# A change to a kernel

A Trainium2 kernel in Tile. Each change is traced through the code before it is run; then its result is given, and at the end why.

## The inputs

From the reference program:

~~~python
D_MODEL = 1024
BATCH = 1
SEQ = 2048
DEPTH = 1
CHUNK = 64
N_MEM = 256
D_MIX = D_MODEL
D_RNN = D_MIX // 2
D_ATT = D_MIX - D_RNN
N_RNN_BLOCKS = 8
RNN_BLOCK = D_RNN // N_RNN_BLOCKS
CONV_WIDTH = 4
RG_LRU_C = 8.0
N_ATT_HEADS = 8
ATT_HEAD_DIM = D_ATT // N_ATT_HEADS
LEFT_CHUNKS = 8
BAND = (LEFT_CHUNKS + 1) * CHUNK
REL_CLIP = 128
N_XHEADS = 4
XHEAD_DIM = D_MODEL // N_XHEADS
N_GROUPS = 4
EXPERTS_PER_GROUP = 8
N_EXPERTS = N_GROUPS * EXPERTS_PER_GROUP
TOP_K = 2
D_EXPERT = D_MODEL // 2
MOE_BLOCK = 128
D_IN_PROJ = 2 * D_RNN + 3 * D_ATT
EPS = 1e-6
NEG_INF = -1e30
kernel_name = 'hymba_style_streaming_hybrid_block'
~~~

The reference program's inputs, by name, type and shape:

~~~text
x: float32 [1, 2048, 1024]
mem: float32 [1, 256, 1024]
ln1_w: float32 [1, 1024]
w_in: float32 [1, 1024, 2560]
conv_w: float32 [1, 4, 512]
conv_b: float32 [1, 512]
rnn_wa: float32 [1, 8, 64, 64]
rnn_ba: float32 [1, 512]
rnn_wx: float32 [1, 8, 64, 64]
rnn_bx: float32 [1, 512]
rnn_lambda: float32 [1, 512]
rel_bias: float32 [1, 8, 257]
gn_rnn_w: float32 [1, 512]
gn_att_w: float32 [1, 512]
w_out: float32 [1, 1024, 1024]
ln2_w: float32 [1, 1024]
mem_norm_w: float32 [1024]
xq_w: float32 [1, 1024, 1024]
xk_w: float32 [1, 1024, 1024]
xv_w: float32 [1, 1024, 1024]
xo_w: float32 [1, 1024, 1024]
ln3_w: float32 [1, 1024]
router_group_w: float32 [1, 1024, 4]
router_group_b: float32 [1, 4]
router_expert_w: float32 [1, 4, 1024, 8]
router_expert_b: float32 [1, 4, 8]
expert_gate_w: float32 [1, 32, 1024, 512]
expert_up_w: float32 [1, 32, 1024, 512]
expert_down_w: float32 [1, 32, 512, 1024]
final_norm_w: float32 [1024]
~~~

## The kernel

This version passes the check below. Parts that the changes do not touch are left out, as marked.

~~~python
from contextlib import ExitStack
import numpy as np
import concourse.bass as bass
import concourse.tile as tile
from concourse import mybir
from concourse.bass import ds, MemoryType
from concourse.masks import make_identity
F32 = mybir.dt.float32
F32R = mybir.dt.float32r
BF16 = mybir.dt.bfloat16
I32 = mybir.dt.int32
U32 = mybir.dt.uint32
# ... lines 13 to 15 left out
ET = mybir.EngineType
PSUM = MemoryType.PSUM
DRAM = MemoryType.DRAM
P = 128
S = 2048
D = 1024
KC = D // P
TB = 512
NTB = S // TB
NT = S // P
# ... lines 26 to 28 left out
NE = 32
DE = 512
CAP = 2560
# ... lines 32 to 35 left out
PV = dict(ln1=(0, 8), ln2=(8, 8), memw=(16, 8), gn=(24, 8), convw=(32, 16), convb=(48, 4),
          ba=(52, 4), bx=(56, 4), lam=(60, 4), ln3=(64, 8))
NPV = 72
def f32(ap):
    return ap.bitcast(F32)
class K:
    def __init__(self, tc, a, out, dbg=None):
        self.tc, self.nc, self.a, self.out, self.dbg = tc, tc.nc, a, out, dbg or {}
    def mm3(self, ps, lh, ll, rh, rl, start, stop):
        mm = self.nc.tensor.matmul
        mm(ps, lh, rh, start=start, stop=False)
        mm(ps, lh, rl, start=False, stop=False)
        mm(ps, ll, rh, start=False, stop=stop)
# ... lines 49 to 57 left out
    def consts(self, cp, dp):
# ... lines 59 to 74 left out
        self.h3_d = dp.tile([S + P, D], F32, name="h3_d")
        self.acc_d = dp.tile([S + P, D], F32, name="acc_d")
        self.tab_d = dp.tile([NE * CAP, 2], I32, name="tab_d")
        self.lst_d = dp.tile([1, 2 * 64], I32, name="lst_d")
    def col(self, name, i):
        o, _ = PV[name]
# ... lines 81 to 94 left out
    def split_w(self, raw, shape, eng="mix", pool=None, lo=None):
        nc = self.nc
        wt = (pool or self.pw).tile([P, 2] + shape, F32R, name="w_hl", tag="w")
# ... lines 98 to 124 left out
    def make_h(self, t, rbs):
        nc, a = self.nc, self.a
        for k in range(KC):
            xt = self.pt2.tile([P, TB], F32, name="xt", tag="t2")
# ... lines 129 to 135 left out
    def memory_side(self, pm, between):
# ... lines 137 to 140 left out
        def load(nm, m):
            w = self.php.tile([P, KC, P], F32, name="wkv", tag="t4")
            nc.sync.dma_start(out=w, in_=a[nm][m])
            return w
        raw = []
# ... lines 146 to 151 left out
        rows = []
# ... lines 153 to 173 left out
        for nm in ("xk", "xv"):
# ... lines 175 to 177 left out
            for m in range(KC):
                if nm == "xk" and m == 0:
                    raw.pop(0)
                    wt = wt0
                else:
                    w = raw.pop(0) if raw else load(nm, m)
                    wt = [self.split_w(w[:, 4 * q:4 * q + 4], [4, P], pool=self.pmw) for q in range(2)]
# ... lines 185 to 199 left out
    def fold(self, kv):
# ... lines 201 to 204 left out
        def load():
            for nm in ("xqT", "xo"):
                for h in range(4):
                    raw = []
                    for k in range(2):
                        w = self.php.tile([P, D], F32, name="wqo", tag="t4")
                        nc.sync.dma_start(out=w, in_=a[nm][h, :, k])
                        raw.append(w)
                    for n in range(2):
                        yield [self.split_w(w[:, n * TB:(n + 1) * TB], [TB], pool=self.pmw, lo=eng)
                               for w, eng in zip(raw, (nc.vector, nc.gpsimd))]
# ... lines 216 to 222 left out
        nxt = [next(loads)]
# ... lines 224 to 285 left out
    def load_w(self, c, g):
        nc = self.nc
        wt = self.pw.tile([P, 2, KC, P], F32R, name="w_hl", tag="w")
        for q in range(2):
            ks = slice(4 * q, 4 * q + 4)
            w = self.pt2.tile([P, 4, P], F32, name="w_raw", tag="t2")
# ... lines 292 to 313 left out
    def step(self, c, t, st, wts, gh, gl, fill, h):
# ... lines 315 to 318 left out
        def run(g):
            r = None
            for r in self.proj(wts[g], h):
                fill(cnt[0])
                cnt[0] += 1
            return r
# ... lines 325 to 345 left out
        for gi in range(2):
            pg = self.psM.tile([P, TB], F32, name="pg", tag="m")
# ... lines 348 to 397 left out
    def attention(self, c, t, st, bias):
# ... lines 399 to 404 left out
        live = {}
# ... lines 406 to 418 left out
        def scores(hd, j):
# ... lines 420 to 433 left out
            nm = self.sm.tile([P, 1], F32, name="nm")
# ... lines 435 to 441 left out
        def transp(hd, j):
            pr = live.pop((hd, j))
            if j % 2 == 0:
                live["P", hd, j // 2] = self.r2.tile([P, 2, 10, P], F32R, name="PT")
            PT = live["P", hd, j // 2]
# ... lines 447 to 452 left out
            src = ptp[:, 0:n].rearrange("p (b q) -> p b q", q=P)
            nc.scalar.copy(PT[:, 0, s0:s0 + nb], src)
            nc.vector.tensor_sub(PT[:, 1, s0:s0 + nb], src, f32(PT[:, 0, s0:s0 + nb]))
        def out(hd, pr):
            PT = live["P", hd, pr]
            i0 = 4 * t + 2 * pr
            pav = self.psM.tile([P, 2, P], F32, name="pav", tag="m")
            todo = []
            for u in (4, 3, 2, 1, 0, 5):
# ... lines 462 to 465 left out
                for l in range(2):
                    if u == 0:
                        todo.append((pav[:, 0], lh, PT[:, l, 0]))
                    elif u == 5:
                        todo.append((pav[:, 1], lh, PT[:, l, 9]))
                    else:
                        todo.append((pav, lh, PT[:, l, u:u + 5:4]))
            for ii, (o, lh, rh) in enumerate(todo):
                nc.tensor.matmul(o, lh, rh, start=(ii == 0), stop=(ii == len(todo) - 1))
            own = slice(64 * hd, 64 * hd + 64)
            oth = slice(64 - 64 * hd, 128 - 64 * hd)
            tmp = self.r2.tile([P, 2, P], F32, name="avt")
            nc.scalar.copy(tmp[own], pav[oth])
            nc.vector.tensor_add(ya[own, 2 * pr * P:(2 * pr + 2) * P].rearrange("p (b q) -> p b q", q=P), pav[own], tmp[own])
        def done():
            nc.gpsimd.dma_start(out=self.yT[t][:, 4 + c], in_=ya)
            self.acc_sq(1, t, c, ya)
        units = [(hd, j) for hd in range(2) for j in range(4)]
        slots = [[] for _ in range(13)]
        for i, (hd, j) in enumerate(units):
            slots[i].append(lambda hd=hd, j=j: scores(hd, j))
            slots[i + 3].append(lambda hd=hd, j=j: transp(hd, j))
            if j % 2 == 1:
                slots[i + 5].append(lambda hd=hd, j=j: out(hd, j // 2))
        slots[0].append(vprep)
        slots[12].append(done)
        return slots
    def acc_sq(self, grp, t, c, y):
        nc = self.nc
        d = self.q2_d[grp][t]
        sq = self.pt2.tile([P, TB], F32, name="sq", tag="t2")
        nc.gpsimd.tensor_tensor(sq, y, y, op=ALU.mult)
        if c > 0:
            pq = self.pt2.tile([P, TB], F32, name="sqp", tag="t2")
            nc.sync.dma_start(out=pq, in_=d)
            nc.gpsimd.tensor_tensor(sq, sq, pq, op=ALU.add)
        nc.gpsimd.dma_start(out=d, in_=sq)
    def wout_load(self, k):
        nc = self.nc
        w = self.php.tile([P, D], F32, name="wo_raw", tag="t4")
        nc.sync.dma_start(out=w, in_=self.a["w_out"][:, k])
        if k < 5:
            wt = self.pw.tile([P, 2, D], F32R, name="w_hl", tag="w")
            nc.scalar.copy(wt[:, 0], w)
            nc.gpsimd.tensor_tensor(wt[:, 1], w, f32(wt[:, 0]), op=ALU.subtract)
            self.wo.append((wt[:, 0], wt[:, 1]))
        else:
            th = self.php.tile([P, D], F32R, name="wo_h", tag="t4")
            tl = self.php.tile([P, D], F32R, name="wo_l", tag="t4")
            nc.scalar.copy(th, w)
            nc.vector.tensor_sub(tl, w, f32(th))
            self.wo.append((th, tl))
    def mix_load(self, ht):
        nc = self.nc
        t, hf = divmod(ht, 2)
        cs = slice(256 * hf, 256 * hf + 256)
        q = self.pt2.tile([P, 2, 256], F32, name="q2l", tag="t2")
        ys = []
        for grp in range(2):
            nc.sync.dma_start(out=q[:, grp], in_=self.q2_d[grp][t][:, cs])
            yt = self.php.tile([P, 4, 256], F32, name="yt", tag="t4")
            nc.sync.dma_start(out=yt, in_=self.yT[t][:, 4 * grp:4 * grp + 4, cs])
            ys.append(yt)
# ... lines 529 to 532 left out
        return ys, self.rstd(self.sm, pss, 512, 4, "r1")
    def mix(self, ld):
        nc = self.nc
        ys, r = ld
# ... lines 537 to 541 left out
        for g in range(KC):
            y = ys[g // 4][:, g % 4]
            nc.vector.scalar_tensor_tensor(y, y, self.col("gn", g), rv[:, g // 4], op0=ALU.mult, op1=ALU.mult)
            m = self.pt2.tile([P, 2, 256], F32R, name="mix", tag="t2")
            nc.scalar.copy(m[:, 0], y)
            nc.vector.tensor_sub(m[:, 1], y, f32(m[:, 0]))
            out.append(m)
        return out
    def out_tile(self, it, mx, fill=None):
        nc = self.nc
        i = it % 2
        xr = self.php.tile([P, D], F32, name="xrow", tag="t4")
        nc.sync.dma_start(out=xr, in_=self.a["x"][it * P:(it + 1) * P])
        tok = slice(i * P, (i + 1) * P)
        ss = self.sm.tile([P, 2], F32, name="ss1")
        for n in range(2):
            cs = slice(n * TB, (n + 1) * TB)
            if fill is None:
# ... lines 560 to 562 left out
            o = pool.tile([P, TB], F32, name="po", tag=tag)
            for k in range(KC):
                self.mm3(o, mx[k][:, 0, tok], mx[k][:, 1, tok], self.wo[k][0][:, cs], self.wo[k][1][:, cs],
                         k == 0, k == KC - 1)
                if fill is not None and k % 4 == 3:
                    fill()
            nc.vector.tensor_add(xr[:, cs], xr[:, cs], o)
            ins = nc.scalar.activation(o, xr[:, cs], AF.Square, accum_out=ss[:, n:n + 1])
# ... lines 571 to 573 left out
    def front(self, ctx2, after_attention):
        nc, tc, a = self.nc, self.tc, self.a
        with ExitStack() as ctx:
            E = ctx.enter_context
            self.sm = E(tc.tile_pool(name="f_sm", bufs=4))
            self.pt2 = E(tc.tile_pool(name="f_t2", bufs=21))
            self.php = E(tc.tile_pool(name="f_t4", bufs=12))
            self.pw = E(tc.tile_pool(name="f_w", bufs=5))
            self.psA = E(tc.tile_pool(name="f_psA", bufs=2, space=PSUM))
            self.psM = E(tc.tile_pool(name="f_psM", bufs=2, space=PSUM))
# ... lines 584 to 589 left out
            self.pmw = mem.enter_context(tc.tile_pool(name="f_memw", bufs=7, side="right"))
            self.psF = mem.enter_context(tc.tile_pool(name="f_psF", bufs=4, space=PSUM))
            wts, pre, mk = [], [], None
            def between(m):
# ... lines 594 to 596 left out
                elif m > 3:
                    pre.append(next(mk))
            kv = self.memory_side(pm, between)
            fold = self.fold(kv)
            slots = [[] for _ in range(20)]
            def first(i):
                for _ in range(6):
                    next(fold, None)
                if i == 5:
                    for _ in fold:
                        pass
                    mem.close()
                    self.psS = E(tc.tile_pool(name="f_psS", bufs=1, space=PSUM))
                    self.psT = E(tc.tile_pool(name="f_psT", bufs=1, space=PSUM))
                    self.r2 = R("r_2", 2)
                    self.r3 = R("r_3", 3)
                    self.r4 = R("r_4", 4)
            slots[:6] = [[lambda i=i: first(i)] for i in range(6)]
# ... lines 615 to 625 left out
            for c in range(NC4):
# ... lines 627 to 630 left out
                for t in range(NTB):
                    h = self.load_h(t) if c else pre + list(mk)
                    if c == 0 and t + 1 < NTB:
# ... lines 634 to 636 left out
                        for i in range(6, 10):
                            slots[i].append(lambda: pre.append(next(mk)))
                    if (c, t) == (1, 1):
                        slots[6].append(self.table_init)
                    if t == 0 and c:
                        slots[2].append(lambda c=c, w=wts: w.append(self.load_w(c, 4)))
                    if t == NTB - 1:
                        for k in range(4):
                            slots[2 + 2 * k].append((lambda k=k: nxt_w.append(self.load_w(c + 1, k))) if c + 1 < NC4
                                                    else (lambda k=k: self.wout_load(k)))
                        slots[5].append((lambda: nxt_g.append(gates(c + 1))) if c + 1 < NC4
                                        else (lambda: lds.append(self.mix_load(0))))
# ... lines 649 to 651 left out
                    self.step(c, t, st, wts, gts[0], gts[1], fill, h)
                    if t == 0:
                        for hd in range(2):
                            bt = self.r2.tile([P, 640], F32, name="bias")
                            nc.sync.dma_start(out=bt, in_=a["band"][2 * c + hd])
                            bias.append(bt)
                    new = self.attention(c, t, st, bias)
                    late = slots[10:]
                    slots = new + [[] for _ in range(10)]
                    for i, l in enumerate(late):
# ... lines 662 to 667 left out
            def fill2():
                if flat:
                    for f in flat.pop(0):
                        f()
            mx = self.mix(lds.pop(0))
# ... lines 673 to 675 left out
            for ht in range(8):
                if ht + 1 < 8:
                    lds.append(self.mix_load(ht + 1))
                for i in range(2):
                    it = 2 * ht + i
                    ins = self.out_tile(it, mx, fill2 if it < 4 else None)
                    if i == 0 and ht + 1 < 8:
                        nxt = self.mix(lds.pop(0))
                    if it == 3:
                        while flat:
# ... lines 686 to 688 left out
                    if it > 3:
                        with tc.issue_after(ins.ins if hasattr(ins, "ins") else ins):
                            next(load_A, None)
                mx = nxt
            for _ in load_A:
                pass
    def route_consts(self, cp):
# ... lines 696 to 700 left out
        nc.gpsimd.iota(self.rowbase, pattern=[[CAP, NE]], base=0, channel_multiplier=0,
# ... lines 702 to 711 left out
        self.run = cp.tile([P, NE], BF16, name="run")
        nc.vector.memset(self.run, 0.0)
# ... lines 714 to 719 left out
    def phase2(self):
        nc, tc, a = self.nc, self.tc, self.a
        with ExitStack() as ctx:
            p1 = ctx.enter_context(tc.tile_pool(name="p2_1", bufs=1, reuse_waits="tile"))
            p2 = ctx.enter_context(tc.tile_pool(name="p2_2", bufs=2, reuse_waits="tile"))
            p4 = ctx.enter_context(tc.tile_pool(name="p2_4", bufs=15, reuse_waits="tile"))
# ... lines 726 to 731 left out
            def load_VO():
                for k in range(KC):
                    vt = p1.tile([P, 2, D], F32R, name=f"vo{k}")
                    nc.sync.dma_start(out=f32(vt[:, 1]), in_=self.VO_d[:, k])
                    VO.append(vt)
            ln3 = p1.tile([P, D], F32, name="ln3")
            nc.sync.dma_start(out=ln3, in_=a["ln3"])
            rs2 = self.rstd(p1, self.ss2, D, NT, "rs2")
            T4 = lambda name, shape, dt=F32: p4.tile([P] + shape, dt, name=name, tag="t4")
            def transp_split(src, hi, lo, qs=(0, 1)):
                for q in qs:
                    pt = psT.tile([P, 4, P], F32, name="pt")
                    for k in range(4):
                        nc.tensor.transpose(pt[:, k], src[:, (4 * q + k) * P:(4 * q + k + 1) * P], self.ident)
                    nc.scalar.copy(hi[:, 4 * q:4 * q + 4], pt)
                    if lo is not None:
# ... lines 748 to 759 left out
            def stage_s(i, s, n):
                xh, xl = s["xT"]
                r = rs2[:, i:i + 1]
                if n == 0:
                    s["pr"] = T4("pr", [4, NMEM])
                    for nm in ("mx", "nm", "ls", "rl"):
                        s[nm] = p2.tile([P, 4], F32, name=nm, tag=nm)
                sc = psC.tile([P, 2, NMEM], F32, name="sc")
                pr = s["pr"]
                mx, nm, ls, rl = (s[n_] for n_ in ("mx", "nm", "ls", "rl"))
                hs = slice(2 * n, 2 * n + 2)
                for k in range(KC):
                    self.mm3(sc, xh[:, k], xl[:, k], At[k][:, 0, hs], At[k][:, 1, hs], k == 0, k == KC - 1)
                nc.vector.tensor_reduce(mx[:, hs], sc, axis=AX.X, op=ALU.max)
                nc.vector.tensor_scalar(nm[:, hs], mx[:, hs], r, -1.0, op0=ALU.mult, op1=ALU.mult)
                for h in range(2 * n, 2 * n + 2):
                    nc.scalar.activation(pr[:, h], sc[:, h % 2], AF.Exp, scale=r, bias=nm[:, h:h + 1],
# ... lines 777 to 785 left out
            def stage_v(i, s):
# ... lines 787 to 790 left out
                for n in range(2):
                    cs = slice(n * TB, (n + 1) * TB)
                    po = psP.tile([P, TB], F32, name="po")
                    for k in range(KC):
                        self.mm3(po, qh[:, k], ql[:, k], VO[k][:, 0, cs], VO[k][:, 1, cs], k == 0, k == KC - 1)
                    nc.vector.tensor_add(x2[:, cs], x1[:, cs], po)
                    nc.scalar.activation(x1[:, cs], x2[:, cs], AF.Square, accum_out=ss[:, n:n + 1])
                    s["x2"] = x2
                    if n == 0:
                        yield
                rows = slice(i * P, (i + 1) * P)
                nc.gpsimd.dma_start(out=self.acc_d[rows], in_=x2)
# ... lines 803 to 805 left out
                if i == NT - 1:
                    yield
                h3 = T4("h3", [D])
                nc.vector.scalar_tensor_tensor(h3, x2, r3, ln3, op0=ALU.mult, op1=ALU.mult)
                (nc.sync if i == NT - 1 else nc.gpsimd).dma_start(out=self.h3_d[rows], in_=h3)
                yield
            def stage_rt(i, s, qs=(0, 1)):
                if 0 in qs:
                    s["xt"] = T4("xt", [KC, P])
                transp_split(s["x2"], s["xt"], None, qs)
            def stage_rl(i, s):
                xt = s["xt"]
                pl = ps1.tile([P, 36], F32, name="pl", tag="ps1")
                for k in range(KC):
                    nc.tensor.matmul(pl, xt[:, k], self.wr[:, k], start=(k == 0), stop=(k == KC - 1))
                self.route(p2, ps1, i, pl, s["r3"])
            S_ = [{} for _ in range(NT + 1)]
# ... lines 823 to 827 left out
            for i in range(NT - 1):
# ... lines 829 to 841 left out
                if i + 2 < NT:
                    stage_t(i + 2, S_[i + 2])
                v = stage_v(i, S_[i])
                next(v)
                if i == NT - 2:
                    stage_p(i + 1, S_[i + 1])
                next(v)
            stage_rt(NT - 2, S_[NT - 2])
            v = stage_v(NT - 1, S_[NT - 1])
            next(v)
            stage_rl(NT - 2, S_[NT - 2])
            self.rstd(p2, self.ss2[:, 0:1], D, 1, "r3")
            stage_rt(NT - 1, S_[NT - 1], (0,))
            next(v)
            stage_rt(NT - 1, S_[NT - 1], (1,))
            stage_rl(NT - 1, S_[NT - 1])
            next(v)
    def route(self, p2, ps1, i, pl, r3):
# ... lines 860 to 862 left out
        nc.vector.scalar_tensor_tensor(lg[:, 0:4], pl[:, 0:4], r3, self.rb36[:, 0:4], op0=ALU.mult, op1=ALU.add)
        nc.vector.scalar_tensor_tensor(lg[:, 8:40], pl[:, 4:36], r3, self.rb36[:, 4:36], op0=ALU.mult, op1=ALU.add)
# ... lines 865 to 870 left out
        ge = p2.tile([P, 4], F32, name="ge")
        gs = p2.tile([P, 1], F32, name="gs")
        nc.scalar.activation(ge, lg[:, 0:4], AF.Exp, bias=ngm, accum_out=gs)
# ... lines 874 to 880 left out
        nc.vector.tensor_tensor(lgm, lg[:, 8:40].rearrange("p (g e) -> p g e", g=4),
                                pen.unsqueeze(2).to_broadcast([P, 4, 8]), op=ALU.add)
# ... lines 883 to 889 left out
        wt = p2.tile([P, 4], F32, name="wt")
        nm1 = p2.tile([P, 1], F32, name="nm1")
        nc.vector.tensor_scalar_mul(nm1, e8[:, 0:1], -1.0)
        nc.scalar.activation(wt[:, 2:3], e8[:, 1:2], AF.Exp, bias=nm1)
        nc.vector.tensor_scalar_add(wt[:, 3:4], wt[:, 2:3], 1.0)
        rw = p2.tile([P, 1], F32, name="rw")
        nc.vector.reciprocal(rw, wt[:, 3:4])
        nc.vector.tensor_mul(wt[:, 0:1], rw, gp)
        nc.vector.tensor_mul(wt[:, 1:2], wt[:, 0:1], wt[:, 2:3])
# ... lines 899 to 905 left out
        nc.tensor.matmul(pp, self.ones_b, self.run, start=False, stop=True)
        nc.vector.tensor_add(self.run, self.run, ms)
# ... lines 908 to 918 left out
        nc.vector.tensor_copy(pair[:, :, 1].bitcast(F32), wt[:, 0:2])
        st = [nc.gpsimd.indirect_dma_start(
            out=self.tab_d, out_offset=bass.IndirectOffsetOnAxis(ap=dsti[:, k:k + 1], axis=0),
            in_=pair[:, k], in_offset=None) for k in range(2)]
        self.tc.declare_no_dep(st[1].ins, st[0].ins, reason="a place in the lists each")
    def slots(self, cp):
        nc, tc = self.nc, self.tc
        with tc.tile_pool(name="sl", bufs=1, side="right") as p, tc.tile_pool(name="sl_ps", bufs=1, space=PSUM, side="right") as ps:
            pc = ps.tile([P, NE], F32, name="pc")
            nc.tensor.matmul(pc, self.ones_b, self.run, start=True, stop=True)
            pcc = ps.tile([NE, 1], F32, name="pcc")
            nc.tensor.matmul(pcc, self.run, self.ones_b[:, 0:1], start=True, stop=True)
# ... lines 931 to 941 left out
            pe = ps.tile([1, NE], F32, name="pe")
            nc.tensor.matmul(pe, self.iotap[0:NE], R, start=True, stop=True)
            self.es = cp.tile([1, NE], I32, name="es")
            nc.vector.tensor_copy(self.es, pe)
    def overflow(self, p, pt, st):
        nc = self.nc
        b1 = p.tile([NE, 1], F32, name="b1")
        nc.vector.tensor_scalar(b1, self.rank, 3.0, 64.0, op0=ALU.is_lt, op1=ALU.mult)
        b2 = p.tile([NE, 1], F32, name="b2")
        nc.vector.tensor_scalar(b2, self.rank, 16.0, 64.0, op0=ALU.is_lt, op1=ALU.mult)
        base = p.tile([NE, 1], F32, name="base")
        nc.vector.tensor_scalar(base, b1, b2, 128.0, op0=ALU.add, op1=ALU.add)
        j16 = p.tile([NE, 16], F32, name="j16")
        nc.vector.tensor_scalar(j16, self.iota32[0:NE, 0:16], 128.0, base, op0=ALU.mult, op1=ALU.add)
        f2 = p.tile([NE, 16], F32, name="f2")
        nc.vector.tensor_scalar(f2, j16, self.cnt, None, op0=ALU.is_lt)
        inc = p.tile([NE, 16], F32, name="inc")
        nc.vector.tensor_tensor_scan(inc, self.ones[0:NE, 0:16], f2, 0.0, op0=ALU.mult, op1=ALU.add)
        totb = p.tile([NE, 1], BF16, name="totb")
        nc.vector.tensor_copy(totb, inc[:, 15:16])
        po = pt[0:NE, 0:1]
        nc.tensor.matmul(po, self.tri[0:NE, 0:NE], totb, start=True, stop=True)
        pn = pt[0:1, 1:2]
        nc.tensor.matmul(pn, totb, self.ones_b[0:NE, 0:1], start=True, stop=True)
        self.n_over = p.tile([1, 2], I32, name="n_over")
        nc.vector.tensor_copy(self.n_over[:, 0:1], pn)
        nc.vector.tensor_scalar_min(self.n_over[:, 1:2], pn, 1.0)
        off = p.tile([NE, 1], F32, name="off")
        nc.vector.tensor_copy(off, po)
        od = p.tile([NE, 16], F32, name="od")
        nc.vector.scalar_tensor_tensor(od, inc, off, f2, op0=ALU.add, op1=ALU.mult)
        i64 = p.tile([NE, 64], F32, name="i64")
        nc.gpsimd.iota(i64, pattern=[[1, 64]], base=1, channel_multiplier=0, allow_small_or_imprecise_dtypes=True)
        val = p.tile([NE, 16], F32, name="val")
        nc.vector.tensor_scalar_mul(val, j16, 1.0 / 64)
        ecap = p.tile([NE, 1], F32, name="ecap")
        nc.vector.tensor_scalar_mul(ecap, self.iotap[0:NE], float(CAP // 64))
        nc.vector.tensor_scalar(val, val, ecap, None, op0=ALU.add)
        pl = pt[0:1, 128:256].rearrange("p (a b) -> p a b", a=2)
        sel = st[0:NE].rearrange("p (a b) -> p a b", a=16)
        for j in range(16):
            nc.vector.tensor_scalar(sel[:, j], i64, od[:, j:j + 1], None, op0=ALU.is_equal)
        for j in range(16):
            nc.tensor.matmul(pl[:, 0], val[:, j:j + 1], sel[:, j], start=(j == 0), stop=(j == 15))
        for j in range(16):
            nc.tensor.matmul(pl[:, 1], self.iotap[0:NE], sel[:, j], start=(j == 0), stop=(j == 15))
        li = p.tile([1, 2, 64], I32, name="li")
        nc.vector.tensor_copy(li, pl)
        nc.sync.dma_start(out=self.lst_d, in_=li.rearrange("p a b -> p (a b)"))
    def moe(self):
# ... lines 992 to 1001 stand in the diff
            p3f = pool("m_f", 1)
            psX = pool("m_psX", 1, space=PSUM)
            psG = pool("m_psG", 3, space=PSUM)
# ... lines 1005 to 1053 stand in the diff
                xv = b.xs[0:n].rearrange("p (k r) -> p k r", r=KC)
                for k in range(KC):
                    nc.tensor.transpose(px[:, k], xv[:, :, k], self.ident[0:n, 0:n])
                if n == P:
                    xh = p3.tile([P, KC, P], F32R, name="xh")
                    xl = p3.tile([P, KC, P], F32R, name="xl")
                    b.x = [(xh, 0), (xh, 1), (xl, 0)]
                else:
                    xr = pxr.tile([P, KC, P], F32R, name="xr")
                    xh, xl = xr[:, :, 0:n], xr[:, :, n:2 * n]
# ... lines 1064 to 1081 stand in the diff
                n = b.n
                lo = T2("lo", [P, DE])
                nc.scalar.copy(lo[0:n], pg[n:2 * n])
                nc.vector.tensor_add(lo[0:n], lo[0:n], pg[0:n])
                return lo
            def act(b, pg):
                n = b.n
                g = whole(b, pg, "g")
                th = T2("th", [P, DE])
                nc.scalar.activation(th[0:n], g[0:n], AF.Tanh, scale=0.5)
                nc.vector.scalar_tensor_tensor(th[0:n], th[0:n], 1.0, g[0:n], op0=ALU.add, op1=ALU.mult)
                b.sg = th
            def hmid(b, pu):
                n = b.n
                u = whole(b, pu, "u")
                nc.vector.scalar_tensor_tensor(b.sg[0:n], b.sg[0:n], b.wh[0:n], u[0:n], op0=ALU.mult, op1=ALU.mult)
            def htrans(b):
                n = b.n
                ph = psH.tile([P, 4, n], F32, name="ph", tag="ph")
                hv = b.sg[0:n].rearrange("p (k r) -> p k r", r=4)
                for k in range(4):
                    nc.tensor.transpose(ph[:, k], hv[:, :, k], self.ident[0:n, 0:n])
                if n == P:
                    hth = T2("hth", [P, 4, P], F32R)
                    htl = T2("htl", [P, 4, P], F32R)
                    b.h = [(hth, 0), (hth, 1), (htl, 0)]
                else:
                    ht = T2("ht", [P, 4, P], F32R)
                    hth, htl = ht[:, :, 0:n], ht[:, :, n:2 * n]
                    b.h = [(ht, 0), (ht, 1)]
                nc.scalar.copy(hth, ph)
                nc.vector.tensor_sub(htl, ph, f32(hth))
            def add_rows(b, ys, op=ALU.add):
# ... lines 1115 to 1147 stand in the diff
                ss = pti.tile([P, 1], F32, name="fss")
                nc.scalar.activation(f32(junk)[0:n].rearrange("p a b -> p (a b)"), src[0:n], AF.Square, accum_out=ss[0:n])
                r = self.rstd(pti, ss, D, 1, "fr")
                nc.vector.scalar_tensor_tensor(dst[0:n], src[0:n], r[0:n], fw[0:n], op0=ALU.mult, op1=ALU.mult)
            def out_rows(b, src):
                return nc.gpsimd.indirect_dma_start(out=self.out[0], in_=src[0:b.n], in_offset=None,
                                             out_offset=bass.IndirectOffsetOnAxis(ap=b.ti[0:b.n, 0:1], axis=0),
                                             bounds_check=S - 1, oob_is_err=False)
            def acc_rows(b, dst):
                nc.gpsimd.indirect_dma_start(out=dst[0:b.n], out_offset=None, in_=self.acc_d,
# ... lines 1158 to 1192 stand in the diff
                    nc.vector.tensor_add(b.rows[0:b.n], b.rows[0:b.n], ys[0:b.n])
                    norm(b.new, b.rows, b.n)
                def end(l):
                    for _ in l.step:
# ... lines 1197 to 1230 stand in the diff
                def step(n):
# ... lines 1232 to 1284 stand in the diff
                for b in last.blks:
                    add_rows(b, b.rows, ALU.bypass)
                n = nc.values_load(self.n_over[0:1, 0:1], min_val=0, max_val=64)
                def listed(i, name, bound):
                    v = pti.tile([1, 1], I32, name="ue")
                    nc.sync.dma_start(out=v, in_=self.lst_d[:, ds(i, 1)])
                    return nc.values_load(v[0:1, 0:1], engines=[ET.SP], min_val=0, max_val=bound)
                with tc.For_i(0, n, 1) as i:
# ... lines 1293 to 1311 stand in the diff
    def dump(self, name, tiles):
        if name in self.dbg:
            for i, t in enumerate(tiles):
                self.nc.sync.dma_start(out=self.dbg[name][i], in_=t)
    def build(self, stop=9):
        tc = self.tc
        with ExitStack() as ctx:
            cp = ctx.enter_context(tc.tile_pool(name="const", bufs=1))
            dp = ctx.enter_context(tc.tile_pool(name="scr", bufs=1, space=DRAM))
            self.consts(cp, dp)
            self.rnn_consts(cp)
            self.route_consts(cp)
            with ExitStack() as c2:
                def load_A():
# ... lines 1326 to 1328 left out
                    for i, t in enumerate(self.x1_pre):
                        self.nc.sync.dma_start(out=t, in_=self.x1_d[i])
                    for k in range(KC):
                        t = pa.tile([P, 2, 4, NMEM], F32R, name=f"At{k}")
                        self.nc.scalar.dma_start(out=f32(t[:, 1]), in_=self.A_d[:, k])
                        self.At.append(t)
                        yield
# ... lines 1336 to 1343 left out
                self.dump("x2", [self.acc_d])
                self.dump("h3", [self.h3_d])
# ... lines 1346 to 1349 left out
def prep(inp):
# ... lines 1351 to 1354 left out
    o["xT"] = x.T.reshape(KC, P, NTB, TB).transpose(2, 1, 0, 3)
# ... lines 1356 to 1365 left out
    for gi, s in enumerate(("rnn_wa", "rnn_wx")):
# ... lines 1367 to 1372 left out
    def put(name, arr):
        st, n = PV[name]
        pv[:, st:st + n] = arr.reshape(n, P).T
    put("ln1", f("ln1_w")[0])
    put("ln2", f("ln2_w")[0])
    put("memw", f("mem_norm_w"))
    put("gn", np.concatenate([f("gn_rnn_w")[0], f("gn_att_w")[0]]))
    put("convw", f("conv_w")[0].reshape(4, 4, P).transpose(1, 0, 2))
    put("convb", f("conv_b")[0])
    put("ba", f("rnn_ba")[0])
    put("bx", f("rnn_bx")[0])
    put("lam", f("rnn_lambda")[0])
    put("ln3", f("ln3_w")[0])
# ... lines 1386 to 1391 left out
    o["wr"] = np.concatenate([f("router_group_w")[0], f("router_expert_w")[0].transpose(1, 0, 2).reshape(D, NE)],
                             axis=1).reshape(KC, P, 36).transpose(1, 0, 2)
# ... lines 1394 to 1396 left out
    o["gate"] = f("expert_gate_w")[0]
    o["up"] = f("expert_up_w")[0]
    o["down"] = f("expert_down_w")[0]
    return {k: np.ascontiguousarray(v, dtype=np.float32) for k, v in o.items()}
def kernel(**inputs):
# ... lines 1402 to 1405 left out
    for name, arr in prep(inputs).items():
        arrays[f"in_{name}_dram"] = arr
        aps[name] = nc.dram_tensor(f"in_{name}_dram", arr.shape, F32, kind="ExternalInput").ap()
# ... lines 1409 to 1413 left out
~~~

## The check

Each version is built for the chip and then run in the instruction-level simulator with its race detector on. The run must end, and the outputs must be finite and agree with the reference within bounds. A version can fail by a data race, a semaphore race, a deadlock, NaN or inf, wrong values, a read of memory that it has not written, or a refusal by the build. The simulator fills memory that was never written with NaN and refuses most reads of bytes that still belong to an earlier tile. Tile gives a tile its slot at its first write; tiles of one tag take their slots in the order in which the code first writes them, while other ready work may be reordered; a deadlock over slots is found when the kernel is built. The race detector takes semaphore waits and drains, with what follows from them, as order. Queue order serves between TensorE's matmuls and transposes, except in the row-tile case below; on another engine it does not order a compute instruction's write after an earlier compute instruction's read, whatever the distance. It also counts as data races, when nothing orders them, two engines on one PSUM bank and 32-partition quadrant, reads included; two matmuls from different row tiles of one tiling mode into one bank and quadrant; and two Pool instructions in which different Q7 cores both read or both write the same 16 partitions, the cores being counted from each operand's start partition. A wait on an engine's compute instruction covers its earlier compute instructions. Most reads of SBUF or PSUM bytes last written under another tensor's name are refused, padding included.

## Change 1, to the kernel above

~~~diff
--- before.py
+++ after.py
@@ -992,10 +992,11 @@
         nc, tc, a = self.nc, self.tc, self.a
         with ExitStack() as ctx:
             pool = lambda name, bufs, **kw: ctx.enter_context(tc.tile_pool(name=name, bufs=bufs, reuse_waits="tile", **kw))
-            praw = pool("m_raw", 3)
-            pw = pool("m_w", 7)
-            pti = pool("m_ti", 5)
-            p4 = pool("m_4", 3)
+            praw = pool("m_raw", 7)
+            pw = pool("m_w", 13)
+            pti = pool("m_ti", 8)
+            pxs = pool("m_xs", 2)
+            pys = pool("m_ys", 2)
             p2 = pool("m_2", 8)
             pxr = pool("m_xr", 2)
             p3 = pool("m_3", 3)
@@ -1005,49 +1006,57 @@
             psH = pool("m_psH", 1, space=PSUM)
             psY = pool("m_psY", 2, space=PSUM)
             T2 = lambda name, shape, dt=F32: p2.tile(shape, dt, name=name, tag="t2")
+            CH = 1024
             class Weights:
                 def __init__(w):
                     w.todo, w.raw, w.ready = [], [], []
+                    w.live = 0
                 def add(w, e):
-                    w.todo += [(nm, e, half) for nm in ("gate", "up", "down") for half in range(2)]
-                def load(w, eng=nc.sync):
-                    if w.todo:
-                        nm, e, half = w.todo.pop(0)
-                        raw = praw.tile([P, 2048], F32, name="w_raw")
+                    w.todo += [(nm, e, q) for nm in ("gate", "up", "down") for q in range(4)]
+                def load(w):
+                    while len(w.raw) < 7 and w.todo:
+                        nm, e, q = w.todo.pop(0)
+                        raw = praw.tile([P, CH], F32, name="w_raw")
                         src = a[nm][ds(e, 1)].rearrange("o (p r) f -> (o p) (r f)", p=P)
-                        eng.dma_start(out=raw, in_=src[:, half * 2048:(half + 1) * 2048])
+                        nc.sync.dma_start(out=raw, in_=src[:, q * CH:(q + 1) * CH])
                         w.raw.append(raw)
-                def split(w):
-                    if not w.raw:
+                def split(w, n=1):
+                    for _ in range(n):
                         w.load()
-                    if w.raw:
-                        raw = w.raw.pop(0)
-                        wt = pw.tile([P, 2, 2048], F32R, name="w_hl")
-                        for q in range(2):
-                            s_ = slice(q * 1024, (q + 1) * 1024)
-                            nc.scalar.copy(wt[:, 0, s_], raw[:, s_])
-                            nc.vector.tensor_sub(wt[:, 1, s_], raw[:, s_], f32(wt[:, 0, s_]))
-                        w.ready.append(wt)
-                        while len(w.raw) < 3 and w.todo:
+                        if w.raw and w.live < 13:
+                            w.live += 1
+                            raw = w.raw.pop(0)
+                            wt = pw.tile([P, 2, CH], F32R, name="w_hl")
+                            nc.scalar.copy(wt[:, 0], raw)
+                            nc.vector.tensor_sub(wt[:, 1], raw, f32(wt[:, 0]))
+                            w.ready.append(wt)
                             w.load()
                 def take(w):
                     if not w.ready:
                         w.split()
                     return w.ready.pop(0)
+            class Matrix:
+                def __init__(m):
+                    m.q = []
+                def __getitem__(m, i):
+                    while len(m.q) <= i:
+                        m.q.append(w.take())
+                    return m.q[i]
             class Blk:
                 pass
-            def gather(row, n):
+            def index(row, n):
                 b = Blk()
                 b.n = n
                 b.ti = pti.tile([P, 2], I32, name="ti")
                 nc.sync.dma_start(out=b.ti[0:n], in_=self.tab_d[ds(row, n)])
+                return b
+            def fetch(b):
+                n = b.n
+                b.xs = pxs.tile([P, D], F32, name="xs")
+                nc.gpsimd.indirect_dma_start(out=b.xs[0:n], out_offset=None, in_=self.h3_d,
+                                             in_offset=bass.IndirectOffsetOnAxis(ap=b.ti[0:n, 0:1], axis=0))
                 b.wh = pti.tile([P, 1], F32, name="wh")
                 nc.vector.tensor_scalar_mul(b.wh[0:n], b.ti[0:n, 1:2].bitcast(F32), 0.5)
-                xs = p4.tile([P, D], F32, name="xs", tag="t4")
-                nc.gpsimd.indirect_dma_start(out=xs[0:n], out_offset=None, in_=self.h3_d,
-                                             in_offset=bass.IndirectOffsetOnAxis(ap=b.ti[0:n, 0:1], axis=0))
-                b.xs = xs
-                return b
             def xtrans(b):
                 n = b.n
                 px = psX.tile([P, KC, n], F32, name="px", tag="px")
@@ -1064,18 +1073,20 @@
                     b.x = [(xr, 0), (xr, 1)]
                 nc.scalar.copy(xh, px)
                 nc.vector.tensor_sub(xl, px, f32(xh))
-            def gu(b, w0, w1):
+            def gu(b, m, mid=None, done=True):
                 pg = psG.tile([P, DE], F32, name="pg")
                 np_ = len(b.x)
                 for k in range(KC):
-                    wt = w0 if k < 4 else w1
-                    cs = slice((k % 4) * DE, (k % 4 + 1) * DE)
+                    wt = m[k // 2]
+                    cs = slice((k % 2) * DE, (k % 2 + 1) * DE)
                     for i, (x, l) in enumerate(b.x):
                         nc.tensor.matmul(pg, x[:, k], wt[:, l, cs], start=(k == 0 and i == 0),
                                          stop=(k == KC - 1 and i == np_ - 1))
-                    if k == 3:
-                        yield None
-                yield pg
+                    if k % 2:
+                        w.live -= done
+                        if k < KC - 1 and mid:
+                            mid(k // 2)
+                return pg
             def whole(b, pg, name):
                 if b.n == P:
                     return pg
@@ -1115,33 +1126,27 @@
                 nc.gpsimd.indirect_dma_start(out=self.acc_d, in_=ys[0:b.n], in_offset=None, compute_op=op,
                                              out_offset=bass.IndirectOffsetOnAxis(ap=b.ti[0:b.n, 0:1], axis=0),
                                              bounds_check=S - 1, oob_is_err=False)
-            def down(b, d0, d1, put=add_rows):
+            def down(b, m, put=add_rows, mid=None, done=True):
                 n = b.n
-                ys = p4.tile([P, D], F32, name="ys", tag="t4")
+                ys = pys.tile([P, D], F32, name="ys")
                 for nn in range(2):
                     o = psY.tile([P, TB], F32, name="py")
                     ps = [(k, i) for i in range(2) for k in range(4)] if len(b.h) == 2 else \
                         [(k, i) for k in range(4) for i in range(2)] + [(k, 2) for k in range(4)]
                     for j, (k, i) in enumerate(ps):
                         h, l = b.h[i]
-                        wt = d0 if k < 2 else d1
-                        cs = slice((k % 2) * D + nn * TB, (k % 2) * D + (nn + 1) * TB)
-                        nc.tensor.matmul(o, h[:, k], wt[:, l, cs], start=(j == 0), stop=(j == len(ps) - 1))
+                        nc.tensor.matmul(o, h[:, k], m[k][:, l, nn * TB:(nn + 1) * TB], start=(j == 0),
+                                         stop=(j == len(ps) - 1))
                     yv = ys[0:n, nn * TB:(nn + 1) * TB]
                     if n == P:
                         nc.scalar.copy(yv, o)
                     else:
                         nc.scalar.copy(yv, o[n:2 * n])
                         nc.vector.tensor_add(yv, yv, o[0:n])
-                    if nn == 0:
-                        yield
+                    if nn == 0 and mid:
+                        mid()
+                w.live -= 4 * done
                 put(b, ys)
-                yield
-            def run(gen):
-                r = None
-                for r in gen:
-                    pass
-                return r
             tail = []
             def norm(dst, src, n):
                 junk = pxr.tile([P, KC, P], F32R, name="xr")
@@ -1158,35 +1163,35 @@
                                              in_offset=bass.IndirectOffsetOnAxis(ap=b.ti[0:b.n, 0:1], axis=0))
             class Last:
                 def begin(l, blks):
-                    t = f32(pw.tile([P, 2, 2048], F32R, name="w_hl")).rearrange("p a (b d) -> p (a b) d", d=D)
                     l.blks = blks
-                    for i, b in enumerate(blks):
-                        b.rows, b.new = t[:, i], t[:, 2 + i]
+                    for b in blks:
+                        t = f32(pw.tile([P, 2, CH], F32R, name="w_hl"))
+                        b.rows, b.new = t[:, 0], t[:, 1]
                         acc_rows(b, b.rows)
                     l.step = l.steps()
                 def steps(l):
-                    tiles, half = [], []
+                    tiles = []
                     def load():
                         j = len(tiles)
-                        if j < 3:
-                            xt = praw.tile([P, 2, D], F32, name="w_raw")
+                        if j < 6:
+                            xt = praw.tile([P, CH], F32, name="w_raw").rearrange("p (b d) -> p b d", b=1)
+                            rows = slice(j * P, (j + 1) * P)
                         else:
-                            if not half:
-                                w = f32(pw.tile([P, 2, 2048], F32R, name="w_hl"))
-                                half.extend(w[:, q].rearrange("p (b d) -> p b d", d=D) for q in range(2))
-                            xt = half.pop(0)
-                        rows = slice(j * 2 * P, (j + 1) * 2 * P)
-                        nc.sync.dma_start(out=xt, in_=self.acc_d[rows].rearrange("(p b) d -> p b d", b=2))
-                        tiles.append((xt, self.out[0, rows].rearrange("(p b) d -> p b d", b=2)))
-                    for i in range(NT // 2):
-                        while len(tiles) < min(NT // 2, i + 7):
+                            xt = f32(pw.tile([P, 2, CH], F32R, name="w_hl"))
+                            rows = slice((2 * j - 6) * P, (2 * j - 4) * P)
+                        n = xt.shape[1]
+                        nc.sync.dma_start(out=xt, in_=self.acc_d[rows].rearrange("(p b) d -> p b d", b=n))
+                        tiles.append((xt, self.out[0, rows].rearrange("(p b) d -> p b d", b=n)))
+                    for i in range(11):
+                        while len(tiles) < min(11, i + 9):
                             load()
                         if i == 0:
                             yield
                         xt, o = tiles[i]
-                        for q in range(2):
+                        n = xt.shape[1]
+                        for q in range(n):
                             norm(xt[:, q], xt[:, q], P)
-                            if q:
+                            if q == n - 1:
                                 nc.sync.dma_start(out=o, in_=xt)
                             yield
                 def put(l, b, ys):
@@ -1197,34 +1202,32 @@
                         pass
                     st = [out_rows(b, b.new) for b in l.blks]
                     tc.declare_no_dep(st[1].ins, st[0].ins, reason="rows of other tokens")
-            def unit(w, blks, ahead=(), last=None):
-                g0, g1 = w.take(), w.take()
-                ge = gu(blks[0], g0, g1)
-                next(ge)
+            def unit(blks, ahead=(), last=None):
+                g, u, d = Matrix(), Matrix(), Matrix()
                 pend = tail.pop() if tail else None
+                def pump(q):
+                    w.split()
+                def first(q):
+                    if q == 1 and pend:
+                        htrans(pend[0])
+                    if q < 2 or not pend:
+                        w.split()
+                one = len(blks) == 1
+                act(blks[0], gu(blks[0], g, first, one))
                 if pend:
-                    htrans(pend[0])
-                w.split()
-                act(blks[0], next(ge))
-                w.split()
-                if pend:
-                    run(down(*pend))
-                w.split()
+                    down(*pend, mid=w.split)
+                    w.split()
+                else:
+                    w.split()
                 for b in blks[1:]:
-                    act(b, run(gu(b, g0, g1)))
+                    act(b, gu(b, g, lambda q: w.split() if q == 1 else None))
                 for b in ahead[0:1]:
                     xtrans(b)
-                u0, u1 = w.take(), w.take()
-                ge = gu(blks[0], u0, u1)
-                next(ge)
                 w.split()
-                hmid(blks[0], next(ge))
-                for b in ahead[1:]:
-                    xtrans(b)
-                w.split()
-                d0, d1 = w.take(), w.take()
                 put = add_rows
                 if last:
+                    while w.raw:
+                        w.split()
                     last.begin(blks)
                     put = last.put
                     next(last.step)
@@ -1232,53 +1235,57 @@
                     if last:
                         for _ in range(n):
                             next(last.step)
-                if len(blks) == 2:
-                    ge = gu(blks[1], u0, u1)
-                    next(ge)
-                    htrans(blks[0])
-                    step(2)
-                    hmid(blks[1], next(ge))
-                    w.split()
-                    dn = down(blks[0], d0, d1, put)
-                    next(dn)
-                    htrans(blks[1])
+                hmid(blks[0], gu(blks[0], u, pump, one))
+                for b in ahead[1:]:
+                    xtrans(b)
+                w.split()
+                if not one:
+                    def mid(q):
+                        if q == 1:
+                            htrans(blks[0])
+                        step(1)
+                        w.split()
+                    hmid(blks[1], gu(blks[1], u, mid))
+                    down(blks[0], d, put, lambda: (step(1), w.split()), False)
                     step(1)
-                    next(dn)
-                    dn = down(blks[1], d0, d1, put)
-                    step(1)
-                    next(dn)
-                    step(1)
-                    run(dn)
                 else:
-                    tail.append((blks[0], d0, d1))
-                    w.split()
+                    w.split(2)
+                tail.append((blks[-1], d, put))
+            def drain():
+                b, d, put = tail.pop()
+                htrans(b)
+                down(b, d, put)
             order = [0, 16] + [r for q in range(1, 16) for r in (32 - q, q)]
             order.remove(LAST)
             order.append(LAST)
             def expert(i):
-                if i < NE:
-                    e = nc.values_load(self.es[0:1, order[i]:order[i] + 1], engines=[ET.SP], min_val=0, max_val=NE - 1)
-                    w.add(e)
-                    return e
-            def blocks(e, s):
+                if i >= NE:
+                    return []
+                e = nc.values_load(self.es[0:1, order[i]:order[i] + 1], engines=[ET.SP], min_val=0, max_val=NE - 1)
+                w.add(e)
+                s = order[i]
                 sizes = [P, P] if s < 3 else [P, 64] if s < 16 else [P]
-                return [gather(e * CAP + j * P, n) for j, n in enumerate(sizes)]
+                return [index(e * CAP + j * P, n) for j, n in enumerate(sizes)]
             fw = p3f.tile([P, D], F32, name="fw")
             w = Weights()
-            e = expert(0)
-            cur = blocks(e, order[0])
+            cur = expert(0)
+            for b in cur:
+                fetch(b)
             w.load()
+            nxt = expert(1)
             for b in cur:
                 xtrans(b)
             last = Last()
             for i in range(NE):
-                e = expert(i + 1)
-                nxt = blocks(e, order[i + 1]) if e is not None else []
-                unit(w, cur, nxt, last if i + 1 == NE else None)
-                cur = nxt
+                for b in nxt:
+                    fetch(b)
+                after = expert(i + 2)
+                unit(cur, nxt, last if i + 1 == NE else None)
+                cur, nxt = nxt, after
                 if i == 0:
                     nc.sync.dma_start(out=fw, in_=a["fw"])
-                    self.overflow(p3f, psG.tile([P, DE], F32, name="pg"), p4.tile([P, D], F32, name="ov", tag="t4"))
+                    self.overflow(p3f, psG.tile([P, DE], F32, name="pg"), pys.tile([P, D], F32, name="ov", tag="ys"))
+            drain()
             last.end()
             some = nc.values_load(self.n_over[0:1, 1:2], min_val=0, max_val=1)
             with tc.For_i(0, some, 1):
@@ -1293,19 +1300,18 @@
                     u = listed(i, "u", (NE * CAP - P) // 64)
                     e = listed(i + 64, "e", NE - 1)
                     w.add(e)
-                    b = gather(u * 64, P)
+                    b = index(u * 64, P)
+                    fetch(b)
                     xtrans(b)
-                    unit(w, [b])
-                    b, d0, d1 = tail.pop()
-                    htrans(b)
-                    run(down(b, d0, d1))
+                    unit([b])
+                    drain()
                 with tc.For_i(0, n, 1) as i:
                     b = Blk()
                     b.n = P
                     b.ti = pti.tile([P, 2], I32, name="ti")
                     u = listed(i, "u", (NE * CAP - P) // 64)
                     nc.sync.dma_start(out=b.ti, in_=self.tab_d[ds(u * 64, P)])
-                    xs = p4.tile([P, D], F32, name="xs", tag="t4")
+                    xs = pxs.tile([P, D], F32, name="xs")
                     acc_rows(b, xs)
                     norm(xs, xs, P)
                     out_rows(b, xs)
~~~

### Trace

1. The hunks in order.
- Pools: `m_raw` 3→7, `m_w` 7→13, `m_ti` 5→8; `m_4` is replaced by `m_xs` 2 and `m_ys` 2.
- `Weights`: quarters of `CH = 1024` columns in place of halves; a counter `w.live` capped at 13; `split(n)`.
- `Matrix`: takes its quarters from `w.ready` when first indexed.
- `index`/`fetch`: `gather` cut in two; `wh` follows the row gather.
- `gu` and `down`: plain functions with `mid` callbacks and `done` accounting.
- `Last`: 11 pieces (6 of one row block, 5 of two), one `w_hl` tile for each block.
- `unit`: no explicit takes; every unit leaves its last block on `tail`; the next unit or `drain` finishes it.
- Main loop: indices are read two experts ahead; the overflow loop uses `index`, `fetch`, `unit([b])`, `drain()`.

2. Space per partition. Before: raw 3×8, w 7×16, m_4 3×4 KiB = 148 KiB. After: raw 7×4, w 13×8, xs 2×4, ys 2×4 = 148 KiB. The growth is three more slots for each small `m_ti` tag, a few hundred bytes. The constants' total cannot be formed from the printed lines, but the growth is small. PSUM pools are untouched.

3. Quarter geometry. `src` is `(o p) (r f)` with p=128. For gate and up, a row has 8×512 columns, so quarter q holds k=2q and 2q+1; `m[k // 2]` with `(k % 2) * DE` matches. For down, a row has 4×1024 columns, so quarter k is `m[k]`, sliced by `nn * TB`. The indices fit, provided that each Matrix holds its own matrix's quarters.

4. Can `take` pop an empty list? For unit 0 (order 0, two blocks), the first `m[0]` forces a split, live 1; `first` splits at q=0,1,2, live 4, and g holds all four. One more split gives 5; the second block's gu adds one and releases four: live 2, ready 2 (u0,u1). A split makes 3; three pumps, 6; a split, 7; the second up pass adds 3 and releases 4: live 6, ready 6 (down 0..3 and two of the next gate). `down(blks[0], d, ...)` takes d0..d3 and splits once: live 7, ready 3. No empty pop there. With ready empty, at most eight or so tiles are in use, below 13, so a refused split cannot strand `take`.

5. Does the cap match real lifetimes? `done` is False for the first block's passes and true for the last reader, and `w.live -= 4 * done` stands after all matmuls of `down`. Program order never holds more than 13 tiles, so the writes are satisfiable in that order.

6. Which quarter does each lazy take receive? `add` queues gate 0..3, up 0..3, down 0..3 for each expert; `ready` is FIFO; `Matrix.__getitem__` pops at first indexing. Correctness needs first indexing in the order g, u, d, then the next g. In a two-block unit, `down(blks[0], d, ...)` runs inside the unit, so d is filled before the next g. In a one-block unit the branch is only `w.split(2)`, then `tail.append((blks[-1], d, put))`: `d.q` is still empty on return.

7. Run it: order begins [0, 16, 31, 1, ...] apart from LAST. Slot 16 has `sizes = [P]`, one block. Unit 1 starts with live 7, ready 3 (gate 0..2). Its gu splits at q=0 and 1 and releases four: live 5, ready 1 (u0). The old tail's `down` uses the already filled d of unit 0: mid split, release four, split: live 3, ready 3. After a split, 4. The up pass pumps three: live 3, ready 3 (d0..d2). A split adds d3; `split(2)` adds gate 0 and gate 1 of the next expert. At return ready = [d0,d1,d2,d3,g0,g1] and d is empty.

8. Unit 2 begins with `act(blks[0], gu(blks[0], g, first, one))`. Its `m[0]` runs `w.ready.pop(0)`, which yields d0 of unit 1's expert, and then d1, d2, d3. The callback `htrans(pend[0])` indexes no weights. Only afterwards does `down(*pend, mid=w.split)` index its d: it receives gate 0..3 of unit 2's expert, the last two split at q=0 and 1. Does anything restore the pairing? The removed `d0, d1 = w.take(), w.take()` stood before the tail was stored; no printed line replaces it. So unit 2's gate product uses the former expert's down matrix, and the former expert's down uses the next gate. Tiles have equal shape, are fully written, and are ordered by Tile; the counters balance, so nothing raises.

9. Does LAST avoid it? If LAST were 16, the order is 0, 31, ...; 31 is one block too. `Last.end` indexes `st[1]`, so the last unit has two blocks. Every one-block expert, 16 of them, is followed by another unit. The swap occurs whatever LAST is, and for a first block of 128 tokens each time, if the experts have tokens, as they do with 2048 tokens, top 2.

10. Remaining places. `while w.raw` in the last unit: by then only up and down remain, 8 tiles, so the cap cannot make it spin. `Last`: 8 + 2 block tiles + 3 pieces (j=6..8) = 13 slots; piece 9 is loaded at the second `step`, emitted after two up quarters were last read. `ti`: 1 tail + 2 current + 2 next + 2 after = 7 of 8. `xh`: two current and one ahead are 3 of 3; the second ahead is transposed after the first current block's up pass. `xs`: two fetches ahead, the current ones already transposed. The row order of `out` and `acc_d` uses the same `rows` and the same `(p b)` pattern on both sides.

11. Could the swap give NaN first? The bytes are finite weights of ordinary size; Tanh is bounded and the products stay finite. The rows added to `acc_d` are finite but belong to no right expert, for most of the experts, and the final norm does not remove that.

12. Weighing: space, slots, counters and ordering hold as far as the lines show. The lazy `Matrix` after a one-block unit mispairs weights on every schedule, silently. The forecast is a run that ends with finite outputs that miss the reference.

Verdict before the run: it gives wrong values (chance of passing: 3 in 100).

### Result

The version deadlocked.

~~~text
DeadlockException: Deadlock detected!
Tile w_hl_23000 (needed by I-22928, BassTileLoopBlock from kernel.py::1299) is waiting for a slot of tag 'w_hl' (without tag= or offset=, a tile's tag is its name) of pool 'm_w' (bufs=13); only 2 of that tag's slots are held (by w_hl_22561, w_hl_22565), but this control-flow block can't start until as many are free as its body uses.
If the tiles on a line above must be live at the same time, raise bufs= for their tag or give some of them another tag.
  line 1416, in kernel: with tile.TileContext(nc) as tc:
~~~

## Trying a fix

The loop block of the message is most likely the first inner `For_i(0, n, 1)`, whose body calls `unit([b])` and `drain()`. That body writes 3 matrices of 4 quarters, 12 `w_hl` tiles. Before it, inside the outer loop, `add_rows(b, b.rows, ALU.bypass)` reads tiles made outside that loop. The change's `Last.begin` makes one tile for each of two blocks with `b.rows` in each, so both (by inference `w_hl_22561` and `w_hl_22565`) stay held: 13 - 2 = 11 free, 12 needed. The kernel before needed 6 and held 1 of 7. The repair must leave one tile held. Both `rows` fit in one tile and both `new` in another, which `out_rows` last reads before the loop; no space is added. The separate mispairing of steps 6 to 8 is mended too, by filling `d` before a one-block unit returns.

~~~diff
--- before.py
+++ after.py
@@ -1165,7 +1165,8 @@
                 def begin(l, blks):
                     l.blks = blks
-                    for b in blks:
-                        t = f32(pw.tile([P, 2, CH], F32R, name="w_hl"))
-                        b.rows, b.new = t[:, 0], t[:, 1]
+                    rows = f32(pw.tile([P, 2, CH], F32R, name="w_hl"))
+                    new = f32(pw.tile([P, 2, CH], F32R, name="w_hl"))
+                    for i, b in enumerate(blks):
+                        b.rows, b.new = rows[:, i], new[:, i]
                         acc_rows(b, b.rows)
                     l.step = l.steps()
@@ -1251,4 +1252,5 @@
                 else:
                     w.split(2)
+                    d[3]
                 tail.append((blks[-1], d, put))
             def drain():
~~~

One held tile plus 12 in the body is 13, exactly `bufs`. The `new` tile is first written later than before, when up quarters are free, so the count in the last unit does not rise. `d[3]` pops the four down quarters while they head `w.ready`, and the `w.live` sums stay the same. The margin is zero, and races or another tag's shortage that the deadlock hid may still show, but the loop's other pools look roomy. Chance of passing: 80 in 100.

The patched version passed the check.

Counted from the hunk headers of change 1, line 1299 of the message is the first inner `with tc.For_i(0, n, 1) as i:`. The pass confirms that the patched slots suffice for the loop block; the version was not run on a chip. The patch cures the fault and gives up no part of the change, though each shared tile is now freed only after both blocks' last use. "The repair must leave one tile held" is too strict: none held would also fit. `d[3]` was not tested alone, so the effect of the mispairing on the values is not proven.

## Why change 1 failed

The rule comes from the message: this control-flow block could not start until as many slots of the tag were free as its body uses. The outer loop's rows cannot be given up for the inner block. Before the change, one `Last` tile and six halves filled `m_w` exactly. The second fault's rule is that a first-in, first-out list serves a lazy taker rightly only if each matrix has taken all its quarters before the next one takes its first.

On a chip. The build stops while the instructions are being ordered, so no program exists and nothing reaches a chip.

The trace in hindsight. No step counted the overflow loops as blocks. Step 5 says "Program order never holds more than 13 tiles, so the writes are satisfiable in that order"; that assumed slots are claimed tile by tile, while a loop block asks for its body's whole need at once. Step 10 counted `Last` only against the last unit. The printed `add_rows(b, b.rows, ALU.bypass)`, which `w.live` does not count, was the line to add to the quarters of `unit([b])`.

The fault of steps 6 to 8 is a real defect in the printed code, and the patched version closes it with `d[3]`. Its numerical effect was not run. Step 12 ranked it first, although a build that stops comes before any value. Its words "space, slots, counters and ordering hold as far as the lines show" are false for the slots.

To carry over. When a change alters how many slots of a tag a loop body uses, or how many tiles of that tag that the body does not use stay live across the loop, add both and compare with `bufs`. Use the body's whole need, since here the block could not start until that many slots were free.
